# A change to a kernel

A Trainium2 kernel in Tile. Each change is traced through the code before it is run; then its result is given, and at the end why.

## The inputs

From the reference program:

~~~python
D_MODEL = 1024
BATCH = 1
SEQ = 256
DEPTH = 2
N_EVEN = (DEPTH + 1) // 2
N_ODD = DEPTH // 2
A_QK_DIM = 64
A_V_DIM = 2 * A_QK_DIM
A_WIDTH = D_MODEL // 2
A_HEADS = A_WIDTH // A_V_DIM
ROPE_DIM = A_QK_DIM // 4
ROPE_THETA = 500000.0
Q_BLOCK = 128
B_WIDTH = D_MODEL // 2
B_HEADS = 8
B_HEAD_DIM = B_WIDTH // B_HEADS
CONV_WIDTH = 4
LRU_C = 8.0
IN_WIDTH = 3 * A_WIDTH + 2 * B_WIDTH
POOL_WINDOWS = (2, 4, 8, 16)
POOL_GROUPS = len(POOL_WINDOWS)
POOL_GROUP_DIM = D_MODEL // POOL_GROUPS
FFN_DIM = 2816
N_EXPERTS = 8
TOP_K = 2
EXPERT_DIM = 3584
NORM_EPS = 1e-6
SUBLN_EPS = 1e-5
kernel_name = "hybrid_diffattn_rglru_pool_moe"
~~~

The reference program's inputs, by name, type and shape:

~~~text
x: float32 [1, 256, 1024]
ln_mix_even: float32 [1, 1024]
w_in_even: float32 [1, 1024, 2560]
lam_q1: float32 [1, 64]
lam_k1: float32 [1, 64]
lam_q2: float32 [1, 64]
lam_k2: float32 [1, 64]
subln_g: float32 [1, 128]
conv_w: float32 [1, 4, 512]
conv_b: float32 [1, 512]
rg_wa: float32 [1, 8, 64, 64]
rg_ba: float32 [1, 8, 64]
rg_wx: float32 [1, 8, 64, 64]
rg_bx: float32 [1, 8, 64]
rg_lam: float32 [1, 512]
w_out_even: float32 [1, 1024, 1024]
ln_ffn_even: float32 [1, 1024]
ffn_wg: float32 [1, 1024, 2816]
ffn_wu: float32 [1, 1024, 2816]
ffn_wd: float32 [1, 2816, 1024]
ln_mix_odd: float32 [1, 1024]
pool_w: float32 [1, 4, 256, 256]
pool_scale: float32 [1, 1024]
ln_ffn_odd: float32 [1, 1024]
router_w: float32 [1, 1024, 8]
moe_wg: float32 [1, 8, 1024, 3584]
moe_wu: float32 [1, 8, 1024, 3584]
moe_wd: float32 [1, 8, 3584, 1024]
final_g: float32 [1024]
~~~

## The kernel

This version passes the check below. Parts that the changes do not touch are left out, as marked.

~~~python
import math
from contextlib import ExitStack
import numpy as np
import concourse.bass as bass
import concourse.tile as tile
from concourse import mybir
from concourse._compat import with_exitstack
F32 = mybir.dt.float32
F32R = mybir.dt.float32r
BF16 = mybir.dt.bfloat16
I32 = mybir.dt.int32
U32 = mybir.dt.uint32
AF = mybir.ActivationFunctionType
OP = mybir.AluOpType
AX = mybir.AxisListType
P = 128
S = 256
D = 1024
KD = D // P
NT = S // P
W = 2048
H = 4
FFN = 2816
FC = FFN // 256
E = 8
ED = 3584
EC = ED // 256
WINDOWS = (2, 4, 8, 16)
NEG = -1.0e30
RA, RB = 5, 3
MOE0 = 10 + 4 + 3 * FC + 1
LAM_INIT = 0.8 - 0.6 * math.exp(-0.3 * 0)
C_ID, C_MASK, C_TRI, C_ONE, C_IOTA, C_ROPE, C_BAND = 0, 128, 256, 384, 512, 640, 704
NB = 3 * 4 * P
C_END = C_BAND + NB
Q_LNE, Q_LNF, Q_LNO, Q_LNR, Q_SUB, Q_CW, Q_CB, Q_BA, Q_BX, Q_LAM = 0, 8, 16, 24, 32, 33, 49, 53, 57, 61
Q_END = 65
R_OG, R_FG, R_PS, R_LQ = 0, D, 2 * D, 3 * D
R_END = 3 * D + 256
@with_exitstack
def hybrid_kernel(ctx, tc, x, cst, prm, row, gate, rtr, w_in, w_out, w_gu, w_dn, w_pool, m_gu, m_dn, out, dbg=None):
    nc = tc.nc
    act, dve, pool, pe, sp = nc.scalar, nc.vector, nc.gpsimd, nc.tensor, nc.sync
    ctx.enter_context(tc.manual_schedule())
    keep = ctx.enter_context(tc.tile_pool(name="keep", bufs=1))
    raws = ctx.enter_context(tc.tile_pool(name="raws", bufs=RA))
    halves = ctx.enter_context(tc.tile_pool(name="halves", bufs=3))
    ps = ctx.enter_context(tc.tile_pool(name="ps", bufs=1, space=bass.MemoryType.PSUM))
    def bank(tag, name):
        return ps.tile([P, 512], F32, tag=tag, name=name, bufs={"acc": 4, "gu": 3, "tp": 1}[tag])
    def dump(name, ap):
        if dbg is not None and name in dbg:
            nc.sync.dma_start(dbg[name], ap)
    h = keep.tile([P, NT, D], F32, name="h")
    cs = keep.tile([P, C_BAND], F32, name="cs")
    pr = keep.tile([P, Q_END], F32, name="pr")
    act.dma_start(cs[:, 0:P], cst[:, 0:P])
    act.dma_start(pr, prm)
    for t in range(NT):
        sp.dma_start(h[:, t, :], x[t * P:(t + 1) * P, :])
    ident = cs[:, C_ID:C_ID + P]
    order = [("in", w_in[i]) for i in range(10)]
    order += [("out", w_out[i]) for i in range(4)]
    for c in range(FC + 1):
        if c < FC:
            order += [("gu", w_gu[2 * c]), ("gu", w_gu[2 * c + 1])]
        if c > 0:
            order += [("dn", w_dn[c - 1])]
# ... lines 69 to 75 left out
    slots = [raws] * RA
    def load_to(n):
        while at["load"] < min(n, len(order)):
            i = at["load"]
            r = slots[at["slot"] % len(slots)].tile([P, W], F32, tag="raw", name=f"raw{i}")
            at["slot"] += 1
            cut = 2 if i < 2 else 1
            for a in range(cut):
                s_ = slice(a * W // cut, (a + 1) * W // cut)
                sp.dma_start(r[:, s_], order[i][1][:, s_])
            raw[i] = r
            at["load"] += 1
    def split_half(i, a, cut):
        if i >= len(order):
            return
        r = raw[i]
        if a == 0:
            if order[i][0] == "pool":
                v_ = r.rearrange("p (g k c) -> p g k c", g=4, k=2)
                scale = rows_["ps"].rearrange("p (g c) -> p g c", g=4)
                for k in range(2):
                    pool.tensor_tensor(v_[:, :, k, :], v_[:, :, k, :], scale, op=OP.mult)
            split[i] = [halves.tile([P, W], F32R, tag=tag, name=f"{tag}{i}") for tag in ("hi", "lo")]
        hi, lo = split[i]
        s_ = slice(a * W // cut, (a + 1) * W // cut)
        act.activation(hi[:, s_], r[:, s_], AF.Copy)
        dve.tensor_sub(lo[:, s_], r[:, s_], hi[:, s_].bitcast(F32))
        if a == cut - 1:
            del raw[i]
    def run_piece(products, jobs=None, cut=2):
        i = at["piece"]
        at["piece"] += 1
        mms = products(*split.pop(i))
        n = len(mms)
        for q in range(4):
            if q == 0:
                load_to(i + 1 + len(slots))
            if q % (4 // cut) == 0:
                split_half(i + 2, q * cut // 4, cut)
            for job in (jobs or {}).get(q, ()):
                job()
            for dst, l, r, start, stop in mms[q * n // 4:(q + 1) * n // 4]:
                pe.matmul(dst, l, r, start=start, stop=stop)
    def three(lh, ll, rh, rl):
        return ((lh, rh), (ll, rh), (lh, rl))
    def halve(dh, dl, src, scale=None):
        if scale is None:
            act.activation(dh, src, AF.Copy)
            dve.tensor_sub(dl, src, dh.bitcast(F32))
        else:
            act.activation(dh, src, AF.Copy, scale=scale)
            dve.scalar_tensor_tensor(dl, src, scale, dh.bitcast(F32), op0=OP.mult, op1=OP.subtract)
    nwt = keep.tile([P, 2, 8], F32, name="nwt")
    def rstd_of(dst, src, n, eps):
        w = src.shape[-1]
        v_, t_ = nwt[:, 0, 0:w], nwt[:, 1, 0:w]
        dve.tensor_scalar(v_, src, 1.0 / n, eps, op0=OP.mult, op1=OP.add)
        dve.tensor_scalar(dst.bitcast(I32), v_.bitcast(I32), -0.5, float(0x5F3759DF), op0=OP.mult, op1=OP.add)
        for _ in range(3):
            dve.scalar_tensor_tensor(t_, dst, -0.5, dst, op0=OP.mult, op1=OP.mult)
            dve.tensor_mul(t_, t_, v_)
            dve.scalar_tensor_tensor(dst, t_, 1.5, dst, op0=OP.add, op1=OP.mult)
    ssq = keep.tile([P, NT, 4], F32, name="ssq")
    ss2 = keep.tile([P, NT], F32, name="ss2")
    rs = keep.tile([P, NT], F32, name="rs")
    junk = keep.tile([P, D // 2], BF16, name="junk")
    idb = keep.tile([P, P], BF16, name="idb")
    def squares(j, n):
        w = D // n
        for t in range(NT):
            act.activation(junk[:, 0:w], h[:, t, j * w:(j + 1) * w], AF.Square, accum_out=ssq[:, t, j:j + 1])
    def finish_rs(n):
        dve.tensor_reduce(ss2, ssq[:, :, 0:n], axis=AX.X, op=OP.add)
        rstd_of(rs, ss2, D, 1e-6)
    def new_xt(name):
        return [keep.tile([P, KD, S], F32R, tag="x" + p, name=name + p, bufs=2) for p in "hl"]
    def transpose_pair(kk):
        b = bank("gu", f"xt{kk}").rearrange("p (k s) -> p k s", k=2)
        for k2 in range(2):
            for t in range(NT):
                k = 2 * kk + k2
                pe.transpose(b[:, k2, t * P:(t + 1) * P], h[:, t, k * P:(k + 1) * P], ident)
        return b
    def halve_pair(kk, b, dst, gain):
        for k2 in range(2):
            k = 2 * kk + k2
            halve(dst[0][:, k, :], dst[1][:, k, :], b[:, k2, :], gain[:, k:k + 1])
    load_to(RA)
    rows_ = {}
    with tc.tile_pool(name="mix", bufs=1) as mx:
        act.dma_start(cs[:, P:C_BAND], cst[:, P:C_BAND])
        lq = mx.tile([P, 256], F32, name="lq")
        act.dma_start(lq, row[:, R_LQ:R_END].to_broadcast([P, 256]))
        gw = mx.tile([P, 4, 2, P], F32, name="gw")
        act.dma_start(gw, gate)
        xt = new_xt("xm")
        xth, xtl = xt
        for kk in range(4):
            b = transpose_pair(kk)
            halve_pair(kk, b, xt, pr[:, Q_LNE:Q_LNE + 8])
            if kk < 2:
                split_half(0, kk, 2)
        for a in range(2):
            split_half(1, a, 2)
        dg = mx.tile([P, NT, P], F32, name="dg")
        rsr = mx.tile([P, S], F32, name="rsr")
        rs2 = rsr.rearrange("p (o s) -> p o s", o=1).to_broadcast([P, 2, S])
        def rs_row_a():
            for t in range(NT):
                dve.tensor_scalar(dg[:, t, :], ident, rs[:, t:t + 1], None, op0=OP.mult)
        def rs_row_b():
            b = bank("tp", "rsr")
            for t in range(NT):
                pe.matmul(b[:, t * P:(t + 1) * P], cs[:, C_ONE:C_ONE + P], dg[:, t, :], start=True, stop=True)
            act.activation(rsr, b[:, 0:S], AF.Copy)
        maskb = mx.tile([P, NT, 512], BF16, name="maskb")
        xb = mx.tile([P, 4, S + 4], F32, name="xb")
        st = mx.tile([P, 8, 4], F32, name="st")
        lam = pr[:, Q_LAM:Q_LAM + 4]
        z, y, y2, pp, nsp, psp = (st[:, i, :] for i in range(6))
        lv = mx.tile([P, 8], F32, name="lv")
        nlam = lv[:, 5:6]
        gs8 = mx.tile([P, 1], F32, name="gs8")
        def prepare_a():
            pool.memset(xb[:, :, 0:4], 0.0)
            pool.tensor_scalar(y, lam, -1.0, 0.0, op0=OP.mult, op1=OP.max)
            pool.tensor_scalar(z, lam, 0.0, None, op0=OP.max)
            pool.tensor_tensor(z, z, y, op=OP.add)
            act.activation(z, z, AF.Exp, scale=-1.0)
            pool.tensor_tensor(lq[:, 0:128], lq[:, 0:128], lq[:, 128:256], op=OP.mult)
            dve.tensor_reduce(lv[:, 0:2], lq[:, 0:128].rearrange("p (a d) -> p a d", a=2), axis=AX.X, op=OP.add)
            act.activation(lv[:, 2:4], lv[:, 0:2], AF.Exp)
            pool.tensor_scalar(y2, z, 2.0, None, op0=OP.add)
            dve.reciprocal(y2, y2)
        def prepare_b():
            pool.tensor_tensor(z, z, y2, op=OP.mult)
            pool.tensor_tensor(y2, z, z, op=OP.mult)
# ... lines 213 to 226 left out
            for i in range(4):
                pool.tensor_copy(maskb[:, 0, i * P:(i + 1) * P], cs[:, C_MASK:C_MASK + P])
                if i % 2:
                    pool.tensor_copy(maskb[:, 1, i * P:(i + 1) * P], cs[:, C_MASK:C_MASK + P])
        def channels(b):
            def products(hi, lo):
                hi, lo = (w.rearrange("p (k c) -> p k c", k=KD) for w in (hi, lo))
                return [(b[:, c, :], w[:, k, c * P:(c + 1) * P], x_[:, k, :], k == 0 and i == 0, k == KD - 1 and i == 2)
                        for c in range(2) for i, (w, x_) in enumerate(three(hi, lo, xth, xtl)) for k in range(KD)]
            return products
        def tokens(bs, a):
            def products(hi, lo):
                hi, lo = (w.rearrange("p (k c) -> p k c", k=4) for w in (hi, lo))
                return [(bs[t], x_[:, 4 * a + k, t * P:(t + 1) * P], w[:, k, :], 4 * a + k == 0 and i == 0,
                         4 * a + k == KD - 1 and i == 2)
                        for k in range(4) for i, (x_, w) in enumerate(three(xth, xtl, hi, lo)) for t in range(NT)]
            return products
        def ch_bank(nm):
            return bank("acc", nm).rearrange("p (c s) -> p c s", c=2)
        cv = mx.tile([P, 4, S], F32, name="cv")
        qk = mx.tile([P, NT, 2, 512], F32, name="qk")
        v = mx.tile([P, NT, 512], F32, name="v")
        qkT = [mx.tile([P, H, S], F32, name=f"{n}T") for n in "qk"]
        def xb_out(b, pc):
            dve.tensor_tensor(xb[:, 2 * pc:2 * pc + 2, 4:], b, rs2, op=OP.mult)
        def conv(ch):
            act.activation(cv[:, ch, :], xb[:, ch, 4:], AF.Identity, bias=pr[:, Q_CB + ch:Q_CB + ch + 1],
                           scale=pr[:, Q_CW + 12 + ch:Q_CW + 13 + ch])
            for j in range(3):
                i = Q_CW + j * 4 + ch
                dve.scalar_tensor_tensor(cv[:, ch, :], xb[:, ch, 1 + j:1 + j + S], pr[:, i:i + 1], cv[:, ch, :],
                                         op0=OP.mult, op1=OP.add)
        ri = mx.tile([P, 2, 4, S], F32, name="ri")
        gbank = {}
        def gates_a(g, cc):
            b = gbank[g, cc] = bank("gu", f"g{g}{cc}").rearrange("p (c s) -> p c s", c=2)
            for c in range(2):
                pe.matmul(b[:, c, :], gw[:, 2 * cc + c, g, :], cv[:, 2 * cc + c, :], start=True, stop=True)
        def gates_b(g, cc):
            b = gbank[g, cc]
            for c in range(2):
                ch = 2 * cc + c
                bi = (Q_BA, Q_BX)[g] + ch
                act.activation(ri[:, g, ch, :], b[:, c, :], AF.Sigmoid, bias=pr[:, bi:bi + 1])
        la = mx.tile([P, 4, S], F32, name="la")
        th = mx.tile([P, 4, S], F32, name="th")
        a2, rec = ri[:, 0], th
        fl = "p c s -> p (c s)"
        def lru_a():
            for ch in range(4):
                act.activation(la[:, ch, :], ri[:, 0, ch, :], AF.Exp, scale=nsp[:, ch:ch + 1])
                act.activation(th[:, ch, :], ri[:, 0, ch, :], AF.Tanh, scale=psp[:, ch:ch + 1])
            pool.tensor_tensor(cv, cv, ri[:, 1], op=OP.mult)
        def lru_b():
            act.activation(a2, la, AF.Square)
            dve.scalar_tensor_tensor(th.rearrange(fl), a2.rearrange(fl), 1.0, th.rearrange(fl), op0=OP.add, op1=OP.mult)
        def lru_c():
            act.activation(th, th, AF.Sqrt)
            dve.tensor_mul(cv, cv, th)
        def lru_d():
            for ch in range(4):
                dve.tensor_tensor_scan(rec[:, ch, :], la[:, ch, :], cv[:, ch, :], 0.0, op0=OP.mult, op1=OP.add)
        def qk_out(bs, a, t):
            act.activation(qk[:, t, a, :], bs[t], AF.Copy, scale=rs[:, t:t + 1])
        def v_out(bs, t):
            act.activation(v[:, t, :], bs[t], AF.Copy, scale=rs[:, t:t + 1])
        def rope(t, a):
            e_ = (pool, dve)[a]
            r0 = C_ROPE + t * 32
            r_ = mx.tile([P, 2, 8, 16], F32, name="rt", bufs=2)
            q8 = qk[:, t, a, :].rearrange("p (g d) -> p g d", d=64)[:, :, 0:16]
            co = cs[:, r0:r0 + 16].rearrange("p (o c) -> p o c", o=1).to_broadcast([P, 8, 16])
            e_.tensor_tensor(r_[:, 0], q8, co, op=OP.mult)
            for half in range(2):
                sn = cs[:, r0 + 16 + 8 * half:r0 + 24 + 8 * half].rearrange("p (o c) -> p o c", o=1).to_broadcast([P, 8, 8])
                e_.tensor_tensor(r_[:, 1, :, 8 * half:8 * half + 8], q8[:, :, 8 - 8 * half:16 - 8 * half], sn, op=OP.mult)
            e_.tensor_tensor(q8, r_[:, 0], r_[:, 1], op=OP.add)
        qb = {}
        def qkT_a(a, hp):
            b = qb[a, hp] = bank("gu", f"qkT{a}{hp}").rearrange("p (h s) -> p h s", h=2)
            for h2 in range(2):
                for t in range(NT):
                    hd = 2 * hp + h2
                    pe.transpose(b[:, h2, t * P:(t + 1) * P], qk[:, t, a, hd * P:(hd + 1) * P], ident)
        def qkT_b(a, hp):
            (act.copy if hp else dve.tensor_copy)(qkT[a][:, 2 * hp:2 * hp + 2, :], qb[a, hp])
        ws, sb, es = {}, {}, {}
        sm = mx.tile([P, NT, 6, 8], F32, name="sm")
        mxs, nmx, sums, rcp, rat = (sm[:, :, i, :] for i in range(5))
        GROUPS = {0: (0, 0, 4), 1: (1, 0, 2), 2: (1, 2, 2)}
        def scores_a(g):
            t, h0, hs = GROUPS[g]
            nk = (t + 1) * P
            bb = sb[g] = [bank("acc", f"sc{t}{h0}{m}") for m in range(2)]
            for m in range(2):
                pe.matmul(bb[m], idb, maskb[:, t, :], start=True, stop=False)
            for i in range(hs):
                for m in range(2):
                    pe.matmul(bb[m][:, i * nk:(i + 1) * nk], qkT[0][m * 64:(m + 1) * 64, h0 + i, t * P:(t + 1) * P],
                              qkT[1][m * 64:(m + 1) * 64, h0 + i, 0:nk], start=False, stop=i == hs - 1)
        def scores_b(g):
            t, h0, hs = GROUPS[g]
            for m in range(2):
                gs = slice(4 * m + h0, 4 * m + h0 + hs)
                dve.tensor_reduce(mxs[:, t, gs], sb[g][m].rearrange("p (h s) -> p h s", h=hs), axis=AX.X, op=OP.max)
            for m in range(2):
                gs = slice(4 * m + h0, 4 * m + h0 + hs)
                pool.tensor_scalar(nmx[:, t, gs], mxs[:, t, gs], -0.125, None, op0=OP.mult)
        def scores_c(g):
            t, h0, hs = GROUPS[g]
            nk = (t + 1) * P
            for i in range(hs):
                e = es[t, h0 + i] = mx.tile([P, 2, S], F32, name="ex", bufs=4)
                for m in range(2):
                    c = 4 * m + h0 + i
                    act.activation(e[:, m, 0:nk], sb[g][m][:, i * nk:(i + 1) * nk], AF.Exp, bias=nmx[:, t, c:c + 1],
                                   scale=0.125, accum_out=sums[:, t, c:c + 1])
        def scores_d(g):
            t, h0, hs = GROUPS[g]
            nk = (t + 1) * P
            h_a, h_b = slice(h0, h0 + hs), slice(4 + h0, 4 + h0 + hs)
            dve.reciprocal(rcp[:, t, h_b], sums[:, t, h_b])
            dve.reciprocal(rcp[:, t, h_a], sums[:, t, h_a])
            dve.scalar_tensor_tensor(rat[:, t, h_a], sums[:, t, h_a], nlam, rcp[:, t, h_b], op0=OP.mult, op1=OP.mult)
            for hd in range(h0, h0 + hs):
                e = es[t, hd]
                dve.scalar_tensor_tensor(e[:, 0, 0:nk], e[:, 1, 0:nk], rat[:, t, hd:hd + 1], e[:, 0, 0:nk],
                                         op0=OP.mult, op1=OP.add)
        wb = {}
        def weights_a(g):
            t, h0, hs = GROUPS[g]
            b = wb[g] = bank("gu", f"wT{g}")
            n = t + 1
            for i in range(hs):
                for kt in range(n):
                    pe.transpose(b[:, (i * n + kt) * P:(i * n + kt + 1) * P], es[t, h0 + i][:, 0, kt * P:(kt + 1) * P], ident)
        def weights_b(g, eng):
            w_ = ws[g] = mx.tile([P, 512], F32, name=f"wT{g}")
            eng(w_, wb[g])
        ob = {}
        nrm = mx.tile([P, 3, 8], F32, name="nrm")
        def values_a(t):
            o = ob[t] = bank("gu", f"o{t}")
            for hd in range(H):
                g, i = (0, hd) if t == 0 else (1 + hd // 2, hd % 2)
                for kt in range(t + 1):
                    j = i * (t + 1) + kt
                    pe.matmul(o[:, hd * P:(hd + 1) * P], ws[g][:, j * P:(j + 1) * P], v[:, kt, hd * P:(hd + 1) * P],
                              start=kt == 0, stop=kt == t)
        def values_b(t):
            for hd in range(H):
                act.activation(junk[:, 0:P], ob[t][:, hd * P:(hd + 1) * P], AF.Square,
                               accum_out=nrm[:, 0, 4 * t + hd:4 * t + hd + 1])
        def values_c():
            n3 = [nrm[:, i, :].rearrange("p (t h) -> p t h", t=NT) for i in range(3)]
            r0 = rcp[:, :, 0:4]
            dve.tensor_mul(n3[0], n3[0], r0)
            dve.tensor_mul(n3[0], n3[0], r0)
            rstd_of(nrm[:, 1, :], nrm[:, 0, :], P, 1e-5)
            dve.tensor_mul(n3[1], n3[1], r0)
        def values_d(t):
            m = nrm[:, 1, 4 * t:4 * t + 4].rearrange("p (h o) -> p h o", o=1).to_broadcast([P, H, P])
            dve.tensor_tensor(qk[:, t, 0, :].rearrange("p (h d) -> p h d", h=H), ob[t].rearrange("p (h d) -> p h d", h=H),
                              m, op=OP.mult)
        mt = new_xt("mt")
        mth, mtl = mt
        def outT_a(hp):
            b = qb[2, hp] = bank("gu", f"oT{hp}").rearrange("p (h s) -> p h s", h=2)
            for h2 in range(2):
                for t in range(NT):
                    hd = 2 * hp + h2
                    pe.transpose(b[:, h2, t * P:(t + 1) * P], qk[:, t, 0, hd * P:(hd + 1) * P], ident)
        def outT_b(hp):
            halve(mth[:, 2 * hp:2 * hp + 2, :], mtl[:, 2 * hp:2 * hp + 2, :], qb[2, hp], gs8)
        gb = xb[:, :, 4:]
        def gb_a(b, c):
            dve.tensor_tensor(gb[:, c, :], b, rsr, op=OP.mult)
            act.activation(gb[:, c, :], gb[:, c, :], AF.Gelu_apprx_tanh)
        def gb_b(c):
            dve.tensor_mul(rec[:, c, :], rec[:, c, :], gb[:, c, :])
            halve(mth[:, 4 + c, :], mtl[:, 4 + c, :], rec[:, c, :])
        F = lambda f, *a: (lambda: f(*a))
        x0, x1 = ch_bank("x0"), ch_bank("x1")
        run_piece(channels(x0), {1: [F(squares, 0, 2), F(squares, 1, 2)], 2: [F(finish_rs, 2), rs_row_a], 3: [rs_row_b]})
        run_piece(channels(x1), {0: [F(xb_out, x0, 0), prepare_a], 1: [F(conv, 0)], 2: [F(conv, 1), prepare_b]})
        bq = [bank("acc", f"q{t}") for t in range(NT)]
        run_piece(tokens(bq, 0), {0: [F(xb_out, x1, 1)], 1: [F(conv, 2)], 2: [F(conv, 3)], 3: [F(gates_a, 0, 0)]})
        run_piece(tokens(bq, 1), {0: [F(gates_a, 0, 1), F(gates_b, 0, 0)], 1: [F(gates_b, 0, 1), F(gates_a, 1, 0)],
                                  2: [F(gates_a, 1, 1), F(gates_b, 1, 0)], 3: [F(gates_b, 1, 1)]})
        dump("cv", cv)
        bk = [bank("acc", f"k{t}") for t in range(NT)]
        run_piece(tokens(bk, 0), {0: [F(qk_out, bq, 0, 0), F(rope, 0, 0), F(qk_out, bq, 0, 1), F(rope, 1, 0)], 1: [lru_a],
                                  3: [lru_b]})
        run_piece(tokens(bk, 1), {0: [F(qkT_a, 0, 0), lru_c], 1: [F(qkT_a, 0, 1), F(qkT_b, 0, 0)], 2: [F(qkT_b, 0, 1), lru_d]})
        dump("rec", rec)
        bv = [bank("acc", f"v{t}") for t in range(NT)]
        run_piece(tokens(bv, 0), {0: [F(qk_out, bk, 1, 0), F(rope, 0, 1), F(qk_out, bk, 1, 1), F(rope, 1, 1)],
                                  2: [F(qkT_a, 1, 0), F(qkT_a, 1, 1)], 3: [F(qkT_b, 1, 0), F(qkT_b, 1, 1)]})
        run_piece(tokens(bv, 1), {0: [F(scores_a, 0)], 1: [F(scores_b, 0)],
                                  2: [F(scores_c, 0)], 3: [F(scores_a, 1), F(scores_d, 0), F(scores_b, 1)]})
        g0 = ch_bank("g0")
        run_piece(channels(g0), {0: [F(weights_a, 0), F(scores_c, 1), F(v_out, bv, 0),
                                     F(v_out, bv, 1)],
                                 1: [F(weights_b, 0, dve.tensor_copy), F(scores_a, 2), F(scores_d, 1)],
                                 2: [F(scores_b, 2), F(weights_a, 1), F(scores_c, 2), F(values_a, 0)],
                                 3: [F(weights_b, 1, act.copy), F(values_b, 0), F(scores_d, 2), F(weights_a, 2)]})
        g1 = ch_bank("g1")
        run_piece(channels(g1), {0: [F(weights_b, 2, act.copy), F(gb_a, g0[:, 0, :], 0), F(gb_a, g0[:, 1, :], 1), F(values_a, 1)],
                                 1: [F(values_b, 1), F(gb_b, 0), values_c],
                                 2: [F(gb_b, 1), F(values_d, 0), F(values_d, 1)],
                                 3: [F(outT_a, 0), F(outT_a, 1), F(outT_b, 0), F(outT_b, 1), F(gb_a, g1[:, 0, :], 2), F(gb_b, 2)]})
        gb_a(g1[:, 1, :], 3)
        gb_b(3)
        dump("at0", qk[:, 0, 0, :])
    late = ctx.enter_context(tc.tile_pool(name="late", bufs=1))
    rawb = ctx.enter_context(tc.tile_pool(name="rawb", bufs=RB))
    mid_ctx = ExitStack()
    work = mid_ctx.enter_context(tc.tile_pool(name="work", bufs=2))
    xt = new_xt("xf")
    xth, xtl = xt
    def out_products(b):
        def products(hi, lo):
            hi, lo = (w.rearrange("p (k c) -> p k c", k=KD) for w in (hi, lo))
            return [(b[:, t, :], m[:, k, t * P:(t + 1) * P], w[:, k, :], k == 0 and i == 0, k == KD - 1 and i == 2)
                    for t in range(NT) for k in range(KD) for i, (m, w) in enumerate(three(mth, mtl, hi, lo))]
        return products
    def mixed(pc, b):
        hv = h[:, :, pc * 256:(pc + 1) * 256]
        dve.tensor_add(hv, hv, b)
        squares(pc, 4)
    def mixed_t(pc):
        halve_pair(pc, transpose_pair(pc), xt, pr[:, Q_LNF:Q_LNF + 8])
    prev = None
    for pc in range(4):
        b = bank("acc", f"wo{pc}").rearrange("p (t c) -> p t c", t=NT)
        run_piece(out_products(b), {0: [F(mixed, *prev)], 1: [F(mixed_t, prev[0])]} if prev else None)
        prev = (pc, b)
    mixed(*prev)
    def row_of(r0):
        r = late.tile([P, D], F32, tag="row", name=f"row{r0}")
        sp.dma_start(r, row[:, r0:r0 + D].to_broadcast([P, D]))
        return r
    hh = late.tile([P, NT, D], F32R, name="hh")
    hl = late.tile([P, NT, D], F32R, name="hl")
    mid = mid_ctx.enter_context(tc.tile_pool(name="mid", bufs=1))
    rw = mid.tile([P, KD, E], F32, name="rw")
    bah = mid.tile([P, 3, 4, P], F32R, name="bah")
    bal = mid.tile([P, 4, P], F32R, name="bal")
    def load_late():
        sp.dma_start(rw, rtr)
        rows_["ps"] = row_of(R_PS)
        for i in range(2):
            t_ = late.tile([P, (i + 1) * 512], F32, tag="hg", name=f"bnd{i}", bufs=2)
            sp.dma_start(t_, cst[:, C_BAND + 512 * i:C_BAND + 512 * (1 + 2 * i)])
            rows_[i] = t_
    def bands():
        for i in range(2):
            pool.tensor_copy(bah[:, i:1 + 2 * i], rows_[i].rearrange("p (b g s) -> p b g s", g=4, s=P))
        pool.tensor_tensor(bal, rows_[0].rearrange("p (g s) -> p g s", g=4), bah[:, 0].bitcast(F32), op=OP.subtract)
        for k in range(KD):
            pool.tensor_scalar(rw[:, k, :], rw[:, k, :], pr[:, Q_LNR + k:Q_LNR + k + 1], None, op0=OP.mult)
    acc, het = {}, {}
    def gate_up(bs, a):
        def products(hi, lo):
            hi, lo = (w.rearrange("p (k c) -> p k c", k=4) for w in (hi, lo))
            return [(bs[t], x_[:, 4 * a + k, t * P:(t + 1) * P], w[:, k, :], 4 * a + k == 0 and i == 0,
                     4 * a + k == KD - 1 and i == 2)
                    for k in range(4) for t in range(NT) for i, (x_, w) in enumerate(three(xth, xtl, hi, lo))]
        return products
    def down(c):
        def products(hi, lo):
            hi, lo = (w.rearrange("p (k c) -> p k c", k=2) for w in (hi, lo))
            th_, tl_ = het.pop(c)
            if c == 0:
                for n in range(2):
                    for t in range(NT):
                        acc[t, n] = bank("acc", f"dn{t}{n}")
            return [(acc[t, n], x_[:, k, t * P:(t + 1) * P], w[:, k, n * 512:(n + 1) * 512], c == 0 and k == 0 and i == 0,
                     c == FC - 1 and k == 1 and i == 2)
                    for n in range(2) for t in range(NT) for k in range(2) for i, (x_, w) in enumerate(three(th_, tl_, hi, lo))]
        return products
    def hidden_a(c, bs):
        he = het[c] = [work.tile([P, 256], F32, name="he", bufs=3) for t in range(NT)]
        for t in range(NT):
            sg = work.tile([P, 256], F32, name="sg", bufs=2)
            act.activation(sg, bs[t][:, 0:256], AF.Silu, scale=rs[:, t:t + 1])
            dve.scalar_tensor_tensor(he[t], sg, rs[:, t:t + 1], bs[t][:, 256:512], op0=OP.mult, op1=OP.mult)
    def hidden_b(c):
        b = bank("tp", f"heT{c}").rearrange("p (k s) -> p k s", k=2)
        for k2 in range(2):
            for t in range(NT):
                pe.transpose(b[:, k2, t * P:(t + 1) * P], het[c][t][:, k2 * P:(k2 + 1) * P], ident)
        het[c] = b
    def hidden_c(c):
        th_ = work.tile([P, 2, S], F32R, name="heth", bufs=2)
        tl_ = work.tile([P, 2, S], F32R, name="hetl", bufs=2)
        halve(th_, tl_, het[c])
        het[c] = (th_, tl_)
    for c in range(FC):
        bs = [bank("gu", f"gu{c}{t}") for t in range(NT)] if c else None
        jobs = {}
        if c == 0:
            mixed_t(3)
            finish_rs(4)
            dump("h1", h[:, 0, :])
            bs = [bank("gu", f"gu{c}{t}") for t in range(NT)]
            slots += [rawb] * RB
            jobs = {3: [load_late]}
        if c == 2:
            jobs = {1: [bands]}
        run_piece(gate_up(bs, 0), jobs)
        run_piece(gate_up(bs, 1))
        if c > 0:
            run_piece(down(c - 1), {0: [F(hidden_a, c, bs)], 2: [F(hidden_b, c)], 3: [F(hidden_c, c)]})
        else:
            hidden_a(c, bs)
            jobs0 = c
        if c == 0:
            first = (c, bs)
            hidden_b(c)
            hidden_c(c)
    run_piece(down(FC - 1))
    xp = new_xt("xp")
    gain = pr[:, Q_LNO:Q_LNO + 8]
    for n in range(2):
        for t in range(NT):
            hv = h[:, t, n * 512:(n + 1) * 512]
            dve.tensor_add(hv, hv, acc[t, n])
        for kk in (2 * n, 2 * n + 1):
            halve_pair(kk, transpose_pair(kk), xp, gain)
        squares(n, 2)
    finish_rs(2)
    dump("h2", h[:, 0, :])
    pz = {}
    def pool_products(hi, lo):
        hi, lo = (w.rearrange("p (g k c) -> p g k c", g=4, k=2) for w in (hi, lo))
        out = []
        for n in range(2):
            for t in range(NT):
                b = pz[t, n] = bank("acc", f"pw{t}{n}").rearrange("p (g c) -> p g c", g=2)
                out += [(b[:, g2, :], x_[:, 4 * n + 2 * g2 + k2, t * P:(t + 1) * P], w[:, 2 * n + g2, k2, :],
                         k2 == 0 and i == 0, k2 == 1 and i == 2)
                        for g2 in range(2) for k2 in range(2) for i, (x_, w) in enumerate(three(*xp, hi, lo))]
        return out
    def mixed_out(t, n):
        ns = slice(n * 512, (n + 1) * 512)
        halve(hh[:, t, ns], hl[:, t, ns], pz[t, n].rearrange("p g c -> p (g c)"), rs[:, t:t + 1])
# ... lines 574 to 576 left out
    hT = keep.tile([P, KD, S], F32, tag="xh", name="hT", bufs=2)
# ... lines 578 to 593 left out
        for kk in (2 * n, 2 * n + 1):
# ... lines 595 to 603 left out
    rt_ = late.tile([P, 6, NT, E], F32, name="rt_")
    lg, top, cmb, pos, off, tmp8 = (rt_[:, i] for i in range(6))
    idx = late.tile([P, NT, 8], U32, name="idx")
    idf = late.tile([P, NT, 8], F32, name="idf")
    gt = late.tile([P, 4, NT], F32, name="gt")
    oh2 = late.tile([P, NT, E], F32, name="oh2")
    mskb = late.tile([P, NT, E], BF16, name="mskb")
# ... lines 611 to 624 left out
    trib = mid.tile([P, 2, P], BF16, name="trib")
# ... lines 626 to 630 left out
    for t in range(NT):
        hg = late.tile([P, D], F32, tag="hg", name="hg", bufs=2)
# ... lines 633 to 637 left out
    sc4 = late.tile([P, NT, E, 4], F32R, name="sc4")
# ... lines 639 to 658 left out
    work = ctx.enter_context(tc.tile_pool(name="experts", bufs=2))
    selT, xe, scl, sel = {}, {}, {}, {}
    def gather_a(p):
        s_ = sel[p] = work.tile([P, NT, 2, P], F32R, name="sel", bufs=1)
        for t in range(NT):
            for i in range(2):
                dve.tensor_scalar(s_[:, t, i, :], iota, pos[:, t, 2 * p + i:2 * p + i + 1], None, op0=OP.is_equal)
        xe[p] = [v_.rearrange("p k (e s) -> p k e s", e=2) for v_ in new_xt(f"xe{p}")]
    def gather_b(p, kk):
        xh, xl = xe[p]
        b = bank("acc", f"xe{p}{kk}").rearrange("p (k e s) -> p k e s", k=2, e=2)
        for k2 in range(2):
            k = 2 * kk + k2
            for i, (src, t) in enumerate(((hh, 0), (hl, 0), (hh, 1), (hl, 1))):
                pe.matmul(b[:, k2], src[:, t, k * P:(k + 1) * P], sel[p][:, t], start=i == 0, stop=i == 3)
        halve(xh[:, 2 * kk:2 * kk + 2], xl[:, 2 * kk:2 * kk + 2], b)
    def gather_c(p, i):
# ... lines 676 to 681 left out
        selT[e] = work.tile([P, S], F32R, name="selT", bufs=4)
        act.activation(selT[e], b[:, 0:S], AF.Copy)
        s2 = scl[e] = work.tile([P, 8], F32, name="scl", bufs=4)
# ... lines 685 to 688 left out
    def scatter_a(e, n):
        yh = work.tile([P, 512], F32R, name="yh", bufs=2)
        yl = work.tile([P, 512], F32R, name="yl", bufs=2)
        halve(yh, yl, ycc[e][n])
        yparts[e, n] = (yh, yl)
    def scatter_b(e, n, t):
        b = bank("acc", f"sc{e}{t}{n}")
        for i in range(2):
            pe.matmul(b, selT[e][:, t * P:(t + 1) * P], yparts[e, n][i], start=i == 0, stop=i == 1)
        hv = h[:, t, n * 512:(n + 1) * 512]
        dve.tensor_add(hv, hv, b)
    def expert_gate_up(b, e, a):
        def products(hi, lo):
            hi, lo = (w.rearrange("p (k c) -> p k c", k=4) for w in (hi, lo))
            xh, xl = (v_[:, :, e % 2] for v_ in xe[e // 2])
            return [(b, x_[:, 4 * a + k], w[:, k, :], 4 * a + k == 0 and i == 0, 4 * a + k == KD - 1 and i == 2)
                    for k in range(4) for i, (x_, w) in enumerate(three(xh, xl, hi, lo))]
        return products
    def expert_down(n):
        e, c = divmod(n, EC)
        def products(hi, lo):
            hi, lo = (w.rearrange("p (k c) -> p k c", k=2) for w in (hi, lo))
            th_, tl_ = het.pop(n)
            if c == 0:
                ycc[e] = [bank("acc", f"y{e}{i}") for i in range(2)]
            return [(ycc[e][j], x_[:, k, :], w[:, k, j * 512:(j + 1) * 512], c == 0 and k == 0 and i == 0,
                     c == EC - 1 and k == 1 and i == 2)
                    for j in range(2) for k in range(2) for i, (x_, w) in enumerate(three(th_, tl_, hi, lo))]
        return products
    def expert_hidden_a(n, b):
        e = n // EC
        sg = work.tile([P, 256], F32, name="sg", bufs=2)
        he = het[n] = work.tile([P, 256], F32, name="he", bufs=2)
        act.activation(sg, b[:, 0:256], AF.Silu, scale=scl[e][:, 4:5])
        dve.scalar_tensor_tensor(he, sg, scl[e][:, 5:6], b[:, 256:512], op0=OP.mult, op1=OP.mult)
    def expert_hidden_b(n):
        b = bank("tp", f"mt{n}").rearrange("p (k s) -> p k s", k=4)
        for k2 in range(2):
            pe.transpose(b[:, k2, :], het[n][:, k2 * P:(k2 + 1) * P], ident)
        het[n] = b
    def expert_hidden_c(n):
        th_ = work.tile([P, 2, P], F32R, name="heth", bufs=2)
        tl_ = work.tile([P, 2, P], F32R, name="hetl", bufs=2)
        halve(th_, tl_, het[n][:, 0:2, :])
        het[n] = (th_, tl_)
    gather_a(0)
    for kk in range(4):
        gather_b(0, kk)
    slot_scalars()
    for i in range(2):
        gather_c(0, i)
    rows_["fg"] = row_of(R_FG)
    N = E * EC
    for n in range(N):
        e, c = divmod(n, EC)
        jobs = [{}, {}, {}]
        if n:
            jobs[0][0] = [F(expert_hidden_c, n - 1)]
        if c == 1 and e > 0:
            for i, (j, t) in enumerate(((0, 0), (0, 1), (1, 0), (1, 1))):
                jobs[i // 2].setdefault(1 + 2 * (i % 2), []).append(F(scatter_b, e - 1, j, t))
        if e % 2 and e + 1 < E and 5 <= c < 10:
            p = (e + 1) // 2
            if c == 5:
                jobs[1][1] = [F(gather_a, p)]
                jobs[2][2] = [F(gather_b, p, 0)]
            elif c < 9:
                jobs[1][2] = [F(gather_b, p, c - 5)]
# ... lines 757 to 759 left out
        b = bank("gu", f"mg{n}")
        run_piece(expert_gate_up(b, e, 0), jobs[0], 1)
        run_piece(expert_gate_up(b, e, 1), jobs[1], 1)
        jobs[2][0] = [F(expert_hidden_a, n, b)]
        jobs[2].setdefault(3, []).append(F(expert_hidden_b, n))
        if n:
            run_piece(expert_down(n - 1), jobs[2], 1)
            if c == 0:
                for j in range(2):
                    scatter_a(e - 1, j)
        else:
            expert_hidden_a(n, b)
            expert_hidden_b(n)
    expert_hidden_c(N - 1)
    run_piece(expert_down(N - 1), None, 1)
    for j in range(2):
        scatter_a(E - 1, j)
    for j in range(2):
        for t in range(NT):
            scatter_b(E - 1, j, t)
    for n in range(2):
        squares(n, 2)
    finish_rs(2)
    for t in range(NT):
        hg = late.tile([P, D], F32, tag="hg", name="hg", bufs=2)
# ... lines 785 to 799 left out
    src, dst = np.arange(S)[:, None], np.arange(S)[None, :]
# ... lines 801 to 808 left out
def cols(a, n):
    return np.asarray(a).reshape(n, P).T
def rows(w, k):
    kt = w.shape[0] // P
    return w.reshape(kt // k, k, P, w.shape[1]).transpose(0, 2, 1, 3).reshape(kt // k, P, -1)
def layout(i):
# ... lines 815 to 819 left out
    row = np.concatenate([g["ln_ffn_odd"].ravel(), g["final_g"].ravel(), g["pool_scale"].ravel(),
                          g["lam_q1"].ravel(), g["lam_q2"].ravel(), g["lam_k1"].ravel(), g["lam_k2"].ravel()])[None]
    gate = np.zeros((P, 4, 2, P), np.float32)
    for n, w in enumerate((g["rg_wa"][0], g["rg_wx"][0])):
        for c in range(4):
            for k in range(2):
                gate[64 * k:64 * k + 64, c, n, 64 * k:64 * k + 64] = w[2 * c + k]
    wi = g["w_in_even"][0]
    q, k, v, xb, gb = (wi[:, 512 * n:512 * n + 512] for n in range(5))
    half = lambda w: [rows(w[:, n:n + 256], 8) for n in range(0, w.shape[1], 256)]
    w_in = np.concatenate(half(xb) + [rows(w, 4) for w in (q, k, v)] + half(gb), 0)
    w_out = np.concatenate(half(g["w_out_even"][0]), 0)
    def pair(a, b):
        n = a.shape[-1] // 256
        both = np.stack([a.reshape(2, 4, P, n, 256), b.reshape(2, 4, P, n, 256)], 4)
        return both.transpose(3, 0, 2, 1, 4, 5).reshape(2 * n, P, W)
    w_gu = pair(g["ffn_wg"][0], g["ffn_wu"][0])
    w_dn = rows(g["ffn_wd"][0], 2)
    w_pool = g["pool_w"][0].reshape(4, 2, P, 256).transpose(2, 0, 1, 3).reshape(1, P, W)
    m_gu = np.concatenate([pair(g["moe_wg"][0, e], g["moe_wu"][0, e]) for e in range(E)], 0)
    m_dn = rows(g["moe_wd"][0].reshape(E * ED, D), 2)
    rtr = g["router_w"][0].reshape(KD, P, E).transpose(1, 0, 2)
    r = {"x": g["x"][0], "cst": constants(), "prm": prm, "row": row, "gate": gate, "rtr": rtr, "w_in": w_in,
         "w_out": w_out, "w_gu": w_gu, "w_dn": w_dn, "w_pool": w_pool, "m_gu": m_gu, "m_dn": m_dn}
    return {k: np.ascontiguousarray(v) for k, v in r.items()}
def kernel(**inputs):
# ... lines 846 to 849 left out
    for name, a in layout(inputs).items():
        arrays[f"in_{name}"] = a
        args.append(nc.dram_tensor(f"in_{name}", a.shape, mybir.dt.from_np(a.dtype), kind="ExternalInput").ap())
    o = nc.dram_tensor("out_0", (S, D), F32, kind="ExternalOutput").ap()
# ... lines 854 to 858 left out
~~~

## The check

Each version is built for the chip and then run in the instruction-level simulator with its race detector on. The run must end, and the outputs must be finite and agree with the reference within bounds. A version can fail by a data race, a semaphore race, a deadlock, NaN or inf, wrong values, a read of memory that it has not written, or a refusal by the build. The simulator fills memory that was never written with NaN and refuses most reads of bytes that still belong to an earlier tile. Tile gives a tile its slot at its first write; tiles of one tag take their slots in the order in which the code first writes them, while other ready work may be reordered; a deadlock over slots is found when the kernel is built.

## Change 1, to the kernel above

~~~diff
--- before.py
+++ after.py
@@ -59,6 +59,9 @@
     for t in range(NT):
         sp.dma_start(h[:, t, :], x[t * P:(t + 1) * P, :])
     ident = cs[:, C_ID:C_ID + P]
+    warm = keep.tile([P, 2], F32, name="warm")
+    pool.memset(warm, 0.0)
+    act.activation(warm, warm, AF.Copy)
     order = [("in", w_in[i]) for i in range(10)]
     order += [("out", w_out[i]) for i in range(4)]
     for c in range(FC + 1):
@@ -99,7 +102,7 @@
         hi, lo = split[i]
         s_ = slice(a * W // cut, (a + 1) * W // cut)
         act.activation(hi[:, s_], r[:, s_], AF.Copy)
-        dve.tensor_sub(lo[:, s_], r[:, s_], hi[:, s_].bitcast(F32))
+        (pool if a and i < 14 else dve).tensor_tensor(lo[:, s_], r[:, s_], hi[:, s_].bitcast(F32), op=OP.subtract)
         if a == cut - 1:
             del raw[i]
     def run_piece(products, jobs=None, cut=2):
@@ -110,10 +113,10 @@
         for q in range(4):
             if q == 0:
                 load_to(i + 1 + len(slots))
+            for job in (jobs or {}).get(q, ()):
+                job()
             if q % (4 // cut) == 0:
                 split_half(i + 2, q * cut // 4, cut)
-            for job in (jobs or {}).get(q, ()):
-                job()
             for dst, l, r, start, stop in mms[q * n // 4:(q + 1) * n // 4]:
                 pe.matmul(dst, l, r, start=start, stop=stop)
     def three(lh, ll, rh, rl):
@@ -160,21 +163,27 @@
         for k2 in range(2):
             k = 2 * kk + k2
             halve(dst[0][:, k, :], dst[1][:, k, :], b[:, k2, :], gain[:, k:k + 1])
-    load_to(RA)
+    load_to(2)
     rows_ = {}
     with tc.tile_pool(name="mix", bufs=1) as mx:
-        act.dma_start(cs[:, P:C_BAND], cst[:, P:C_BAND])
+        sp.dma_start(cs[:, P:C_BAND], cst[:, P:C_BAND])
+        load_to(3)
         lq = mx.tile([P, 256], F32, name="lq")
-        act.dma_start(lq, row[:, R_LQ:R_END].to_broadcast([P, 256]))
+        sp.dma_start(lq, row[:, R_LQ:R_END].to_broadcast([P, 256]))
+        load_to(4)
         gw = mx.tile([P, 4, 2, P], F32, name="gw")
-        act.dma_start(gw, gate)
+        sp.dma_start(gw, gate)
+        load_to(RA)
         xt = new_xt("xm")
         xth, xtl = xt
+        bs = [transpose_pair(kk) for kk in range(2)]
         for kk in range(4):
-            b = transpose_pair(kk)
-            halve_pair(kk, b, xt, pr[:, Q_LNE:Q_LNE + 8])
-            if kk < 2:
-                split_half(0, kk, 2)
+            if kk == 2:
+                split_half(0, 0, 2)
+            if kk > 1:
+                bs.append(transpose_pair(kk))
+            halve_pair(kk, bs[kk], xt, pr[:, Q_LNE:Q_LNE + 8])
+        split_half(0, 1, 2)
         for a in range(2):
             split_half(1, a, 2)
         dg = mx.tile([P, NT, P], F32, name="dg")
@@ -406,37 +415,51 @@
             dve.tensor_mul(rec[:, c, :], rec[:, c, :], gb[:, c, :])
             halve(mth[:, 4 + c, :], mtl[:, 4 + c, :], rec[:, c, :])
         F = lambda f, *a: (lambda: f(*a))
+        late_jobs = {}
         x0, x1 = ch_bank("x0"), ch_bank("x1")
-        run_piece(channels(x0), {1: [F(squares, 0, 2), F(squares, 1, 2)], 2: [F(finish_rs, 2), rs_row_a], 3: [rs_row_b]})
-        run_piece(channels(x1), {0: [F(xb_out, x0, 0), prepare_a], 1: [F(conv, 0)], 2: [F(conv, 1), prepare_b]})
+        run_piece(channels(x0), {2: [F(squares, 0, 2)], 3: [F(squares, 1, 2)]})
+        run_piece(channels(x1), {0: [F(finish_rs, 2)], 1: [rs_row_a], 2: [rs_row_b], 3: [F(xb_out, x0, 0)]})
         bq = [bank("acc", f"q{t}") for t in range(NT)]
-        run_piece(tokens(bq, 0), {0: [F(xb_out, x1, 1)], 1: [F(conv, 2)], 2: [F(conv, 3)], 3: [F(gates_a, 0, 0)]})
-        run_piece(tokens(bq, 1), {0: [F(gates_a, 0, 1), F(gates_b, 0, 0)], 1: [F(gates_b, 0, 1), F(gates_a, 1, 0)],
-                                  2: [F(gates_a, 1, 1), F(gates_b, 1, 0)], 3: [F(gates_b, 1, 1)]})
+        run_piece(tokens(bq, 0), {0: [F(conv, 0), prepare_a], 1: [F(conv, 1)], 2: [F(xb_out, x1, 1)], 3: [F(conv, 2), prepare_b]})
+        run_piece(tokens(bq, 1), {0: [F(conv, 3)], 1: [F(gates_a, 0, 0)], 2: [F(gates_a, 0, 1), F(gates_b, 0, 0)],
+                                  3: [F(gates_b, 0, 1)]})
         dump("cv", cv)
         bk = [bank("acc", f"k{t}") for t in range(NT)]
-        run_piece(tokens(bk, 0), {0: [F(qk_out, bq, 0, 0), F(rope, 0, 0), F(qk_out, bq, 0, 1), F(rope, 1, 0)], 1: [lru_a],
-                                  3: [lru_b]})
-        run_piece(tokens(bk, 1), {0: [F(qkT_a, 0, 0), lru_c], 1: [F(qkT_a, 0, 1), F(qkT_b, 0, 0)], 2: [F(qkT_b, 0, 1), lru_d]})
+        run_piece(tokens(bk, 0), {0: [F(qk_out, bq, 0, 0), F(rope, 0, 0), F(qk_out, bq, 0, 1), F(rope, 1, 0), F(gates_a, 1, 0)],
+                                  1: [F(gates_a, 1, 1), F(gates_b, 1, 0)], 2: [F(gates_b, 1, 1)], 3: [lru_a]})
+        run_piece(tokens(bk, 1), {0: [F(qkT_a, 0, 0)], 1: [F(qkT_a, 0, 1), F(qkT_b, 0, 0)], 2: [F(qkT_b, 0, 1)], 3: [lru_b]})
+        g0, g1 = ch_bank("g0"), ch_bank("g1")
+        run_piece(channels(g0), {0: [F(qk_out, bk, 1, 0), F(rope, 0, 1), F(qk_out, bk, 1, 1), F(rope, 1, 1)], 1: [lru_c],
+                                 3: [lru_d]})
         dump("rec", rec)
+        run_piece(channels(g1), {0: [F(gb_a, g0[:, 0, :], 0), F(gb_a, g0[:, 1, :], 1), F(qkT_a, 1, 0)],
+                                 1: [F(qkT_a, 1, 1), F(qkT_b, 1, 0)], 2: [F(qkT_b, 1, 1), F(gb_b, 0), F(gb_b, 1)],
+                                 3: [F(scores_a, 0)]})
         bv = [bank("acc", f"v{t}") for t in range(NT)]
-        run_piece(tokens(bv, 0), {0: [F(qk_out, bk, 1, 0), F(rope, 0, 1), F(qk_out, bk, 1, 1), F(rope, 1, 1)],
-                                  2: [F(qkT_a, 1, 0), F(qkT_a, 1, 1)], 3: [F(qkT_b, 1, 0), F(qkT_b, 1, 1)]})
-        run_piece(tokens(bv, 1), {0: [F(scores_a, 0)], 1: [F(scores_b, 0)],
-                                  2: [F(scores_c, 0)], 3: [F(scores_a, 1), F(scores_d, 0), F(scores_b, 1)]})
-        g0 = ch_bank("g0")
-        run_piece(channels(g0), {0: [F(weights_a, 0), F(scores_c, 1), F(v_out, bv, 0),
-                                     F(v_out, bv, 1)],
-                                 1: [F(weights_b, 0, dve.tensor_copy), F(scores_a, 2), F(scores_d, 1)],
-                                 2: [F(scores_b, 2), F(weights_a, 1), F(scores_c, 2), F(values_a, 0)],
-                                 3: [F(weights_b, 1, act.copy), F(values_b, 0), F(scores_d, 2), F(weights_a, 2)]})
-        g1 = ch_bank("g1")
-        run_piece(channels(g1), {0: [F(weights_b, 2, act.copy), F(gb_a, g0[:, 0, :], 0), F(gb_a, g0[:, 1, :], 1), F(values_a, 1)],
-                                 1: [F(values_b, 1), F(gb_b, 0), values_c],
-                                 2: [F(gb_b, 1), F(values_d, 0), F(values_d, 1)],
-                                 3: [F(outT_a, 0), F(outT_a, 1), F(outT_b, 0), F(outT_b, 1), F(gb_a, g1[:, 0, :], 2), F(gb_b, 2)]})
-        gb_a(g1[:, 1, :], 3)
-        gb_b(3)
+        run_piece(tokens(bv, 0), {0: [F(gb_a, g1[:, 0, :], 2), F(gb_a, g1[:, 1, :], 3), F(scores_b, 0)],
+                                  1: [F(scores_c, 0), F(scores_a, 1), F(gb_b, 2), F(gb_b, 3)], 2: [F(scores_b, 1), F(scores_d, 0)],
+                                  3: [F(scores_c, 1), F(weights_a, 0)]})
+        run_piece(tokens(bv, 1), {0: [F(scores_a, 2), F(weights_b, 0, dve.tensor_copy), F(scores_d, 1)],
+                                  1: [F(scores_b, 2), F(weights_a, 1)],
+                                  2: [F(scores_c, 2), F(weights_b, 1, act.copy)], 3: [F(scores_d, 2)]})
+        late_jobs[0] = {0: [F(v_out, bv, 0), F(v_out, bv, 1), F(weights_a, 2)], 1: [F(weights_b, 2, act.copy), F(values_a, 0)],
+                        2: [F(values_a, 1), F(values_b, 0)], 3: [F(values_b, 1), values_c]}
+        late_jobs[1] = {1: [F(values_d, 0), F(values_d, 1)], 2: [F(outT_a, 0), F(outT_a, 1)], 3: [F(outT_b, 0), F(outT_b, 1)]}
+        acc, het = {}, {}
+        def out_products(pc):
+            def products(hi, lo):
+                hi, lo = (w.rearrange("p (k c) -> p k c", k=2) for w in (hi, lo))
+                if pc == 0:
+                    for n in range(2):
+                        for t in range(NT):
+                            acc[t, n] = bank("acc", f"wo{t}{n}")
+                k0 = (4, 6, 0, 2)[pc]
+                return [(acc[t, n], m[:, k0 + k, t * P:(t + 1) * P], w[:, k, n * 512:(n + 1) * 512],
+                         pc == 0 and k == 0 and i == 0, pc == 3 and k == 1 and i == 2)
+                        for n in range(2) for t in range(NT) for k in range(2) for i, (m, w) in enumerate(three(mth, mtl, hi, lo))]
+            return products
+        for pc in range(2):
+            run_piece(out_products(pc), late_jobs[pc])
         dump("at0", qk[:, 0, 0, :])
     late = ctx.enter_context(tc.tile_pool(name="late", bufs=1))
     rawb = ctx.enter_context(tc.tile_pool(name="rawb", bufs=RB))
@@ -444,24 +467,17 @@
     work = mid_ctx.enter_context(tc.tile_pool(name="work", bufs=2))
     xt = new_xt("xf")
     xth, xtl = xt
-    def out_products(b):
-        def products(hi, lo):
-            hi, lo = (w.rearrange("p (k c) -> p k c", k=KD) for w in (hi, lo))
-            return [(b[:, t, :], m[:, k, t * P:(t + 1) * P], w[:, k, :], k == 0 and i == 0, k == KD - 1 and i == 2)
-                    for t in range(NT) for k in range(KD) for i, (m, w) in enumerate(three(mth, mtl, hi, lo))]
-        return products
-    def mixed(pc, b):
-        hv = h[:, :, pc * 256:(pc + 1) * 256]
-        dve.tensor_add(hv, hv, b)
-        squares(pc, 4)
-    def mixed_t(pc):
-        halve_pair(pc, transpose_pair(pc), xt, pr[:, Q_LNF:Q_LNF + 8])
-    prev = None
-    for pc in range(4):
-        b = bank("acc", f"wo{pc}").rearrange("p (t c) -> p t c", t=NT)
-        run_piece(out_products(b), {0: [F(mixed, *prev)], 1: [F(mixed_t, prev[0])]} if prev else None)
-        prev = (pc, b)
-    mixed(*prev)
+    def add_half(n, t):
+        hv = h[:, t, n * 512:(n + 1) * 512]
+        dve.tensor_add(hv, hv, acc[t, n])
+    def norm_pair(kk, gain, dst):
+        halve_pair(kk, transpose_pair(kk), dst, gain)
+    run_piece(out_products(2))
+    lnf = pr[:, Q_LNF:Q_LNF + 8]
+    run_piece(out_products(3), {2: [F(add_half, 0, 0)], 3: [F(add_half, 0, 1)]})
+    norm_pair(0, lnf, xt)
+    norm_pair(1, lnf, xt)
+    squares(0, 2)
     def row_of(r0):
         r = late.tile([P, D], F32, tag="row", name=f"row{r0}")
         sp.dma_start(r, row[:, r0:r0 + D].to_broadcast([P, D]))
@@ -485,7 +501,6 @@
         pool.tensor_tensor(bal, rows_[0].rearrange("p (g s) -> p g s", g=4), bah[:, 0].bitcast(F32), op=OP.subtract)
         for k in range(KD):
             pool.tensor_scalar(rw[:, k, :], rw[:, k, :], pr[:, Q_LNR + k:Q_LNR + k + 1], None, op0=OP.mult)
-    acc, het = {}, {}
     def gate_up(bs, a):
         def products(hi, lo):
             hi, lo = (w.rearrange("p (k c) -> p k c", k=4) for w in (hi, lo))
@@ -522,38 +537,32 @@
         tl_ = work.tile([P, 2, S], F32R, name="hetl", bufs=2)
         halve(th_, tl_, het[c])
         het[c] = (th_, tl_)
+    slots += [rawb] * RB
     for c in range(FC):
-        bs = [bank("gu", f"gu{c}{t}") for t in range(NT)] if c else None
+        bs = [bank("gu", f"gu{c}{t}") for t in range(NT)]
         jobs = {}
         if c == 0:
-            mixed_t(3)
-            finish_rs(4)
-            dump("h1", h[:, 0, :])
-            bs = [bank("gu", f"gu{c}{t}") for t in range(NT)]
-            slots += [rawb] * RB
-            jobs = {3: [load_late]}
+            add_half(1, 0)
+            add_half(1, 1)
+            jobs = {1: [F(norm_pair, 2, lnf, xt), load_late], 2: [F(norm_pair, 3, lnf, xt)], 3: [F(squares, 1, 2)]}
+        if c == 1:
+            jobs = {0: [F(hidden_a, 0, prev)], 2: [F(hidden_b, 0)], 3: [F(hidden_c, 0)]}
         if c == 2:
             jobs = {1: [bands]}
         run_piece(gate_up(bs, 0), jobs)
-        run_piece(gate_up(bs, 1))
+        run_piece(gate_up(bs, 1), {0: [F(finish_rs, 2)]} if c == 0 else None)
         if c > 0:
             run_piece(down(c - 1), {0: [F(hidden_a, c, bs)], 2: [F(hidden_b, c)], 3: [F(hidden_c, c)]})
-        else:
-            hidden_a(c, bs)
-            jobs0 = c
-        if c == 0:
-            first = (c, bs)
-            hidden_b(c)
-            hidden_c(c)
-    run_piece(down(FC - 1))
+        prev = bs
+    dump("h1", h[:, 0, :])
+    run_piece(down(FC - 1), {2: [F(add_half, 0, 0)], 3: [F(add_half, 0, 1)]})
     xp = new_xt("xp")
     gain = pr[:, Q_LNO:Q_LNO + 8]
+    add_half(1, 0)
+    add_half(1, 1)
+    for kk in range(4):
+        norm_pair(kk, gain, xp)
     for n in range(2):
-        for t in range(NT):
-            hv = h[:, t, n * 512:(n + 1) * 512]
-            dve.tensor_add(hv, hv, acc[t, n])
-        for kk in (2 * n, 2 * n + 1):
-            halve_pair(kk, transpose_pair(kk), xp, gain)
         squares(n, 2)
     finish_rs(2)
     dump("h2", h[:, 0, :])
@@ -742,7 +751,9 @@
     for n in range(N):
         e, c = divmod(n, EC)
         jobs = [{}, {}, {}]
-        if n:
+        if n == 1:
+            jobs[0] = {0: [F(expert_hidden_a, 0, prev)], 2: [F(expert_hidden_b, 0)], 3: [F(expert_hidden_c, 0)]}
+        elif n:
             jobs[0][0] = [F(expert_hidden_c, n - 1)]
         if c == 1 and e > 0:
             for i, (j, t) in enumerate(((0, 0), (0, 1), (1, 0), (1, 1))):
@@ -767,9 +778,7 @@
             if c == 0:
                 for j in range(2):
                     scatter_a(e - 1, j)
-        else:
-            expert_hidden_a(n, b)
-            expert_hidden_b(n)
+        prev = b
     expert_hidden_c(N - 1)
     run_piece(expert_down(N - 1), None, 1)
     for j in range(2):
@@ -827,8 +836,8 @@
     wi = g["w_in_even"][0]
     q, k, v, xb, gb = (wi[:, 512 * n:512 * n + 512] for n in range(5))
     half = lambda w: [rows(w[:, n:n + 256], 8) for n in range(0, w.shape[1], 256)]
-    w_in = np.concatenate(half(xb) + [rows(w, 4) for w in (q, k, v)] + half(gb), 0)
-    w_out = np.concatenate(half(g["w_out_even"][0]), 0)
+    w_in = np.concatenate(half(xb) + [rows(w, 4) for w in (q, k)] + half(gb) + [rows(v, 4)], 0)
+    w_out = rows(g["w_out_even"][0], 2)[[2, 3, 0, 1]]
     def pair(a, b):
         n = a.shape[-1] // 256
         both = np.stack([a.reshape(2, 4, P, n, 256), b.reshape(2, 4, P, n, 256)], 4)
~~~

### Trace

1. Hunks in order.
 - `warm` [P,2] in `keep`, written by `pool.memset` and an ACT Copy.
 - Second half of each lo-split moves to `pool` for i < 14.
 - `run_piece`: jobs come before `split_half`.
 - Startup: `cs` rest, `lq` and `gw` go through `sp` among the weight loads; two transposes run ahead on tag `gu`.
 - Mixer schedule rewritten: `finish_rs`, `rs_row_*`, `conv`, `prepare_*`, gates, scores and values move; gb pieces precede v; tag `acc` order changes; `out_products` accumulates over four pieces.
 - `add_half` and `norm_pair` replace `mixed` and `mixed_t`.
 - FFN: `hidden_a/b/c(0)` move into the c = 1 piece; `finish_rs(2)` into piece 15; residual adds into the last down piece.
 - Experts: n = 0 hidden work moves into n = 1.
 - Host: `w_in` order, and `w_out = rows(..., 2)[[2, 3, 0, 1]]`.

2. `warm` and the pool split. `warm` is memset before the Copy reads it. The pool subtract has SBUF operands only (raw, hi, lo), and the Trainium skill's GPSIMD page bars only PSUM from that engine. `bal` already gets an F32R pool subtract. Legal.

3. Space. `warm` pads to 32 B. For the mixer: printed `keep` tiles about 45,504, raws 40,960 and halves 49,152 give 135,616; `mix` about 71,392; total 207,008 of about 212,800. For the experts: 135,616 + late 29,568 + rawb 24,576 + work 22,656 = 212,416, plus 32 gives 212,448. That leaves about 400 B on the printed tiles; tiles in omitted lines are not counted, so this is no full closure, but the growth is 32 B.

4. Startup banks. `gu` has three slots. xt0 and xt1 take two, xt2 the third; xt3 is written after `halve_pair` 0 and 1 have been issued. The PE wait for a slot is met by ACT and DVE work that needs no later PE result. Closed.

5. Host order. Pieces run x0, x1, q0, q1, k0, k1, g0, g1, v0, v1; `w_in` is now xb(2), q(2), k(2), gb(2), v(2). They match. `w_out` pieces are row pairs (4,5), (6,7), (0,1), (2,3), and `k0 = (4, 6, 0, 2)[pc]` agrees. Shape is [4,128,2048].

6. Who writes the padding of `xb` before `conv` reads it? The tile is [P, 4, 260]. `xb_out` writes `xb[:, 2*pc:2*pc+2, 4:]`, columns 4 to 259. Columns 0 to 3 have one printed writer, `pool.memset(xb[:, :, 0:4], 0.0)` in `prepare_a`. `conv(ch)` reads `xb[:, ch, 1 + j:1 + j + S]`: j = 0 reads 1..256, j = 1 reads 2..257, j = 2 reads 3..258. Each trip touches padding.

7. The order of those two. Old: `prepare_a` in piece 1 q = 0, `conv(0)` in piece 1 q = 1. New: piece 1 has `finish_rs`, `rs_row_a`, `rs_row_b` and `xb_out(x0, 0)`, without `prepare_a`. Piece 2 has `{0: [F(conv, 0), prepare_a], 1: [F(conv, 1)], ...}`. `run_piece` calls jobs in list order, so `conv(0)` is traced before the memset.

8. Could the dependency tracker restore the old order? A read traced before a write becomes a write-after-read: the memset waits for the conv reads. The tracker thus fixes the bad order. `prepare_b` is partly left out, but it runs at piece 2 q = 3, so an unseen line there comes too late.

9. What do the bytes hold? `mix` is the first pool opened over that range and no earlier tile is seen there, so columns 1 to 3 of channel 0 were never written and hold the simulator's NaN fill. The ACT pass of `conv(0)` reads only `4:` and is clean. The first DVE `scalar_tensor_tensor`, j = 0, multiplies columns 1..3 by a weight and adds into `cv[:, 0, 0:3]`: tokens 0, 1, 2 become NaN. Then `gates_a(0, 0)` contracts over that chunk, and `lru_d` scans `cv` along the tokens, carrying NaN forward. Channels 1 to 3 are convolved after the memset and stay clean. This is a failure on every schedule.

10. Remaining places: `ex` slots. It has four. `scores_c(0)` fills all four in piece 8 q = 1; q = 3 lists `scores_c(1), weights_a(0)`, so ACT needs slots that the later-listed PE transposes free. Is there a cycle? `weights_a(0)` needs `scores_d(0)` from q = 2, and PE before it needs no ACT work after `scores_c(1)`. No cycle over the engines, provided other ready work proceeds while one tag waits, as the check states.

11. `acc` slots. scores 0 takes k's banks; v takes g0 and g1 after the `gb_a` jobs; scores 1 and 2 reuse the score banks after `scores_c`. `wo` gets four after `v_out` and `scores_c(2)`. `out_products` starts only at pc = 0 and stops at pc = 3, each sum alone in its bank, so no other `first_mm` clears its bits (the Trainium skill's PSUM page). Its left operands exist: `gb_b` 0 to 3 are done by piece 8, `outT_b` before piece 12.

12. Residual and FFN. With 24 matmuls per piece, quarter 0 is (n0,t0) and quarter 1 (n0,t1), so `add_half(0, 0)` at q = 2 reads a finished bank. `gate_up` a = 0 needs k 0..3 from `norm_pair` 0 and 1; pairs 2 and 3 land in piece 14, before a = 1. On `gu`, gu00 and gu01 hold two slots while xt2 and xt3 pass in turn through the third. `finish_rs(2)` in piece 15 follows `squares(1, 2)` and precedes `hidden_a(0)`. Closed.

13. Experts n = 1: `hidden_a/b/c(0)` run in the first gate-up piece, before `expert_down(0)` pops `het[0]`. Closed on printed lines.

14. Weighing. The certain fault is step 7: `conv(0)` ahead of the padding memset. It is met in piece 2, before the ex-slot question in piece 8. The cause is a read of unwritten bytes; the stated mechanism is a NaN fill, while refusal is stated for bytes of an earlier tile, which these are not. So the symptom forecast is NaN in `cv`, with a reported unwritten read as the second possibility.

Verdict before the run: it produces NaN or inf (chance of passing: 4 in 100).

### Result

The version read memory that it had not written, or went out of bounds.

~~~text
RuntimeError: Attempt to read data for sbuf tensor xb_158 (id: 32) accessed memory that's partially uninitialized
~~~

## Trying a fix

Steps 7 and 9 found this fault: `xb_158` in the message is the mixer tile `xb`, partially uninitialized because columns 1 to 3 lack the memset when `conv(0)` reads. The refusal names no NaN, as step 14's second possibility said. The id, 32, only identifies the tensor.

~~~diff
--- before.py
+++ after.py
@@ -421,5 +421,5 @@
         run_piece(channels(x1), {0: [F(finish_rs, 2)], 1: [rs_row_a], 2: [rs_row_b], 3: [F(xb_out, x0, 0)]})
         bq = [bank("acc", f"q{t}") for t in range(NT)]
-        run_piece(tokens(bq, 0), {0: [F(conv, 0), prepare_a], 1: [F(conv, 1)], 2: [F(xb_out, x1, 1)], 3: [F(conv, 2), prepare_b]})
+        run_piece(tokens(bq, 0), {0: [prepare_a, F(conv, 0)], 1: [F(conv, 1)], 2: [F(xb_out, x1, 1)], 3: [F(conv, 2), prepare_b]})
         run_piece(tokens(bq, 1), {0: [F(conv, 3)], 1: [F(gates_a, 0, 0)], 2: [F(gates_a, 0, 1), F(gates_b, 0, 0)],
                                   3: [F(gates_b, 0, 1)]})
~~~

With `prepare_a` first, the memset covers columns 0 to 3 of all four channels before any `conv`, and `xb_out` has already written columns 4 to 259 of channels 0 and 1. No tile, bank or byte is added, and `prepare_b` still follows. The build already passed, so a slot deadlock is unlikely. What remains is a value fault or race later in the schedule, or in omitted lines; the printed producers all precede their readers. Chance of passing: 88 in 100.

The patched version passed the check.

The run confirms the reorder: the refusal is gone, and no second fault showed within the check's bounds (it was not run on a chip). The patch cures the fault and keeps the later placement of `prepare_a` that the change chose. It gives up `conv(0)` standing ahead of `prepare_a`: only the memset had to come first, yet the rest of `prepare_a` now precedes `conv(0)` too.

## Why change 1 failed

The rule that decides the case is that a read must be traced after the write that supplies its bytes; it comes from the order in which `run_piece` calls its jobs and from the check's ban on unwritten reads. Before the change `prepare_a` ran at quarter 0 of piece 1 and `conv(0)` at quarter 1, which protected these lines. A chip would be harmed: `conv` would take whatever bytes lay there into tokens 0 to 2 (not run).

The trace in hindsight. The verdict of failure was right and so was the cause, but the symptom forecast was wrong: NaN was put first and the refused read second. Steps 6 to 8 decided the case and hold.

Step 14 is false in resting on "refusal is stated for bytes of an earlier tile, which these are not": the check also lists a read of memory that the version has not written. The run therefore stopped before the NaN of step 9 could appear in the outputs. Step 14 is also false in ranking the two faults by piece: a deadlock over slots is found when the kernel is built, so one at the `ex` slots would have shown before piece 2 ran.

Step 3 left uncounted the tiles in omitted lines, as it said. The patched version has the same `ex` order as step 10 and passed, so that doubt is settled for the build and the simulator only.

To carry over. When jobs are moved between pieces, check for each job that the writes which supply the bytes it reads, the clear of a tile's padding included, are still traced before it; dependency tracking keeps the traced order and cannot put a late write back in front.
